# A change to a kernel

A Trainium2 kernel in Tile. Each change is traced through the code before it is run; then its result is given, and at the end why.

## The inputs

From the reference program:

~~~python
D_MODEL = 1024
BATCH = 1
SEQ = 2048
DEPTH = 1
DEC_BATCH = 8
DEC_SEQ = 8
PAST_LEN = 16384
PAGE_SIZE = 128
N_META = 16
D_CONV = D_MODEL
CONV_W = 31
D_POOL = D_MODEL
POOL_WINDOWS = (2, 4, 8, 16)
N_POOL_GROUPS = len(POOL_WINDOWS)
POOL_GC = D_POOL // N_POOL_GROUPS
POOL_MAX = max(POOL_WINDOWS)
D_FF = ((8 * D_MODEL // 3 + 127) // 128) * 128
FFN_CONV_W = 3
D_IN = 2 * D_CONV + D_POOL + 2 * D_MODEL
EPS = 1e-6
kernel_name = "hybrid_conformer_pool_convffn_decoder_step"
_first_inputs = setup_inputs
_narrow_inputs = setup_inputs
~~~

The reference program's inputs, by name, type and shape:

~~~text
x_prompt: float32 [1, 2048, 1024]
x_sample: float32 [8, 8, 1024]
state_conv: float32 [1, 8, 30, 1024]
state_pool: float32 [1, 8, 15, 1024]
state_ffn: float32 [1, 8, 2, 5632]
meta_tokens: float32 [16, 1024]
norm1_g: float32 [1, 1024]
w_in: float32 [1, 1024, 5120]
conv_dw: float32 [1, 31, 1024]
conv_b: float32 [1, 1024]
ln_g: float32 [1, 1024]
ln_b: float32 [1, 1024]
w_conv_out: float32 [1, 1024, 1024]
w_pool: float32 [1, 4, 256, 256]
pool_scale: float32 [1, 1024]
w_out: float32 [1, 1024, 1024]
norm2_g: float32 [1, 1024]
w_up: float32 [1, 1024, 5632]
ffn_dw: float32 [1, 3, 5632]
w_down: float32 [1, 2816, 1024]
final_g: float32 [1024]
~~~

## The kernel

This version passes the check below.

~~~python
import sys
from contextlib import ExitStack
import concourse.bass as bass
import concourse.tile as tile
from concourse import mybir
from concourse._compat import with_exitstack
F32 = mybir.dt.float32
F32R = mybir.dt.float32r
I32 = mybir.dt.int32
AF = mybir.ActivationFunctionType
ALU = mybir.AluOpType
P = 128
D = 1024
KC = D // P
F = 2816
FC = F // P
CW = 31
HC = CW - 1
WINS = (2, 4, 8, 16)
HP = 15
NS = 8
TS = 8
NSAMP = NS * TS
N_META = 16
SEQ = 2048
NP_ALL = N_META + SEQ
EPS = 1e-6
MAGIC = float(0x5F3759DF)
NBLK = 3
SBLK = 1
TOT = NP_ALL + NSAMP
_W = TOT // NBLK // 4 * 4
WIDTHS = [_W + 4 * (i >= NBLK - (TOT - NBLK * _W) // 4) for i in range(NBLK)]
assert sum(WIDTHS) == TOT and all(w % 4 == 0 for w in WIDTHS)
COL0 = [sum(WIDTHS[:i]) for i in range(NBLK)]
NPB = [w - (NSAMP if i == SBLK else 0) for i, w in enumerate(WIDTHS)]
WMAX = max(WIDTHS)
O_N1, O_N2, O_FG, O_CB, O_LG, O_LB, O_PS, O_DW = 0, 8, 16, 24, 32, 40, 48, 56
O_FD = O_DW + KC * CW
O_IC = O_FD + 2 * FC * 3
O_ID = O_IC + 4 * 16
NCST = O_ID + P
S_SLOTS = 52
S_COLS = max(HC + WMAX, WMAX + 2)
W_BUFS = 3
RAW_BUFS = 2
F_GROUPS = (6, 6, 5, 5)
LEAD = 3
SURE = 1
MARGIN = 1.0
LATE = 100.0
AHEAD = 4
RESERVE = 3
SLACK = 0.0
OWN = 3
BOTH, FIRST, SECOND = (0, 1), (0,), (1,)
SPLIT = (FIRST, SECOND)
class Pace:
    def __init__(self):
        self.free = dict(pe=0.0, dve=0.0, act=0.0, pool=0.0, dma=0.0)
        self.log = {}
        self.ring = {}
    @staticmethod
    def span(ap):
        return ap.offset, ap.offset + 1 + sum((n - 1) * s for s, n in ap.ap[1:])
    def over(self, ap):
        lo, hi = self.span(ap)
        return [v for (a, b), v in self.log.get(ap.tensor.name, {}).items() if a < hi and lo < b]
    def ready(self, ap, eng=None):
        return max((v[0][0] + (LATE if v[0][1] != eng else 0.0) for v in self.over(ap)), default=0.0)
    def put(self, eng, cost, outs, ins, late=0.0):
        t = self.free[eng]
        for ap in ins:
            t = max(t, self.ready(ap, eng))
        for ap in outs:
            t = max([t] + [e + (LATE if who != eng else 0.0) for v in self.over(ap) for e, who in v])
        self.free[eng] = t + cost * (MARGIN if eng == "dve" else 1.0)
        for k, aps in enumerate((outs, ins)):
            for ap in aps:
                v = self.log.setdefault(ap.tensor.name, {}).setdefault(self.span(ap), [(0.0, ""), (0.0, "")])
                v[k] = max(v[k], (self.free[eng] + late, eng))
    def alloc(self, tag, bufs, ap):
        ring = self.ring.setdefault(tag, [])
        if len(ring) >= bufs:
            old = self.log.get(ring[-bufs], {})
            end = max((max(v) for v in old.values()), default=(0.0, ""))
            self.log.setdefault(ap.tensor.name, {})[self.span(ap)] = [end, (0.0, "")]
        ring.append(ap.tensor.name)
        return ap
class Unit:
    def __init__(self, w, mm, post, needs, wait):
        self.w, self.mm, self.post, self.needs, self.wait = w, mm, post, needs, wait
        self.joined = False
class Task:
    def __init__(self, name, gen):
        self.name, self.gen, self.done, self.cond, self.start, self.after = name, gen, False, None, 0, ()
@with_exitstack
def trunk(ctx: ExitStack, tc: tile.TileContext, A, O):
    nc = tc.nc
    cpool = ctx.enter_context(tc.tile_pool(name="cpool", bufs=1))
    spool = ctx.enter_context(tc.tile_pool(name="spool", bufs=S_SLOTS))
    wpool = ctx.enter_context(tc.tile_pool(name="wpool", bufs=W_BUFS))
    mpool = ctx.enter_context(tc.tile_pool(name="mpool", bufs=2))
    ppool = ctx.enter_context(tc.tile_pool(name="ppool", bufs=4, space=bass.MemoryType.PSUM))
    pace = Pace()
    uid = [0]
    def nm(s):
        uid[0] += 1
        return f"{s}_{uid[0]}"
    def S(cols, dt=F32, what="s"):
        assert cols <= S_COLS
        t = spool.tile([P, cols], dt, tag="s", name=nm(what))
        held.append(t)
        return t
    held = []
    def room(k):
        def ok():
            held[:] = [t for t in held if sys.getrefcount(t) > 3]
            return len(held) + k <= S_SLOTS - RESERVE
        if not ok():
            yield "room", ok
    def PSUM():
        return pace.alloc("ps", 4, ppool.tile([P, 2, 512], F32, tag="ps", name=nm("ps")))
    def size(ap):
        n = 1
        for d in ap.shape[1:]:
            n *= d
        return n
    def tt(out, a, b, op):
        nc.vector.tensor_tensor(out=out, in0=a, in1=b, op=op)
        pace.put("dve", size(out) / 0.96 + 68, [out], [a, b])
    def stt(out, a, s, b, op0, op1):
        nc.vector.scalar_tensor_tensor(out=out, in0=a, scalar=s, in1=b, op0=op0, op1=op1)
        pace.put("dve", size(out) / 0.96 + (68 if isinstance(s, float) else 129), [out], [a, b])
    def ts(out, a, s1, s2, op0, op1=None):
        if op1 is None:
            nc.vector.tensor_scalar(out=out, in0=a, scalar1=s1, scalar2=None, op0=op0)
        else:
            nc.vector.tensor_scalar(out=out, in0=a, scalar1=s1, scalar2=s2, op0=op0, op1=op1)
        pace.put("dve", size(out) / 1.92 + 130, [out], [a])
    def act(out, a, func, **kw):
        nc.scalar.activation(out, a, func, **kw)
        ptr = sum(not isinstance(v, float) for v in kw.values())
        pace.put("act", size(out) / 1.2 + 93 + 93 * ptr + 51 * (a.space == bass.MemoryType.PSUM), [out], [a])
    def pcopy(out, a):
        nc.gpsimd.tensor_copy(out, a)
        pace.put("pool", 220.0, [out], [a])
    def load(out, src):
        nc.sync.dma_start(out=out, in_=src)
        pace.put("dma", size(out) * P * 4 / 340.0, [out], [], late=2000.0)
    def store(dst, src):
        nc.sync.dma_start(out=dst, in_=src)
        pace.put("dma", size(src) * P * 4 / 340.0, [], [src], late=2000.0)
    def mm(out, lhsT, rhs, start, stop, rate=1.0):
        nc.tensor.matmul(out, lhsT=lhsT, rhs=rhs, start=start, stop=stop)
        pace.put("pe", size(out) * rate / 2.4 + 2.5, [out], [lhsT, rhs])
    def split(src, hi, lo):
        act(hi, src, AF.Copy)
        tt(lo, src, hi.bitcast(F32), ALU.subtract)
    cst = cpool.tile([P, NCST], F32, tag="cst", name="cst")
    half = cpool.tile([P, O_FD - O_LG], F32, tag="half", name="half")
    ones = cpool.tile([P, P], F32, tag="ones", name="ones")
    ahist = cpool.tile([P, KC, HC], F32, tag="ahist", name="ahist")
    phist = cpool.tile([P, KC, HP], F32, tag="phist", name="phist")
    hhist = [cpool.tile([P, KC, 2], F32R, tag=f"hhist{i}", name=f"hhist{i}") for i in range(2)]
    uhist = cpool.tile([P, 2 * FC, 2], F32, tag="uhist", name="uhist")
    def col(o):
        return cst[:, o : o + 1]
    def hcol(o):
        return half[:, o - O_LG : o - O_LG + 1]
    def hw(b):
        return WIDTHS[b] // 2
    def cols(b, ts_):
        return ts_[0] * hw(b), (ts_[-1] + 1) * hw(b)
    def sb(ap, b, ts_):
        c0, c1 = cols(b, ts_)
        return ap[:, c0:c1].rearrange("p (a c) -> p a c", a=len(ts_))
    def ps_of(ps, b, ts_, off=0):
        return ps[:, : len(ts_), off : off + hw(b)]
    R = {}
    wq = []
    wsplits = {}
    wstate = {"load": 0, "split": 0, "done": 0}
    def w_loads():
        while wstate["load"] < min(len(wq), wstate["done"] + RAW_BUFS):
            src, n = wq[wstate["load"]][:2]
            raw = pace.alloc("raw", RAW_BUFS, wpool.tile([P, n], F32, tag="raw", name=nm("raw"), bufs=RAW_BUFS))
            load(raw, src)
            wq[wstate["load"]].append(raw)
            wstate["load"] += 1
    def w_split(i):
        while len(wq[i]) < 3:
            yield "cond", lambda: len(wq[i]) > 2
        n, raw = wq[i][1], wq[i][2]
        wh = pace.alloc("wh", W_BUFS, wpool.tile([P, n], F32R, tag="wh", name=nm("wh")))
        wl = pace.alloc("wl", W_BUFS, wpool.tile([P, n], F32R, tag="wl", name=nm("wl")))
        wq[i].append((wh, wl))
        yield "at", max(pace.ready(wh), pace.ready(raw))
        act(wh, raw, AF.Copy)
        yield at(wh)
        tt(wl, raw, wh.bitcast(F32), ALU.subtract)
        wstate["done"] += 1
        w_loads()
    def w_start(first):
        w_loads()
        while wstate["split"] < min(len(wq), first + LEAD):
            j = wstate["split"]
            wsplits[j] = Task(("w", j), w_split(j))
            wstate["split"] += 1
    def w_ahead(i, first):
        w_start(first)
        for j in sorted(wsplits):
            if j > min(i + SURE, first + LEAD - 1):
                break
            t = wsplits.pop(j)
            while not t.done:
                step(t, True)
    def gemm(ps, w, pairs, rng, woff=0):
        wh, wl = w
        last = len(pairs) - 1
        for k, (xh, xl) in enumerate(pairs):
            w0 = woff + k * P
            for i, (c0, c1) in enumerate(rng):
                o = ps[:, i, : c1 - c0]
                mm(o, wl[:, w0 : w0 + P], xh[:, c0:c1], k == 0, False)
                mm(o, wh[:, w0 : w0 + P], xl[:, c0:c1], False, False)
                mm(o, wh[:, w0 : w0 + P], xh[:, c0:c1], False, k == last)
            yield
    def rng(b, ts_, halo=0):
        h = hw(b)
        return [(t * h, (t + 1) * h + halo) for t in ts_]
    def at(ap):
        return "at", pace.ready(ap)
    def rsums(acc, n):
        ps = PSUM()
        k = 1 if n <= 512 else 2
        for t in range(k):
            mm(ps[:, t, : n // k], ones, acc[:, t * (n // k) : (t + 1) * (n // k)], True, True, 4.0)
        return ps[:, :k, : n // k]
    def rstd_of(src, n):
        acc = yield from sumsq(src, n)
        yield at(acc)
        halves = 1 if n <= 512 else 2
        h = n // halves
        at_ = [(t, c) for t in range(halves) for c in [*range(0, h - P + 1, P)] + [h - P] * (h % P > 0)]
        k = len(at_)
        ps = PSUM()
        for j, (t, c) in enumerate(at_):
            mm(ps[:, 0, j : j + 1], acc[:, t * h + c : t * h + c + P], ones[:, :1], True, True, 64.0)
        del acc
        yield at(ps)
        w = mpool.tile([P, 3, 8], F32, tag="rs", name=nm("rs"), bufs=4)
        v, r, t2 = (w[:, i, :k] for i in range(3))
        ts(v, ps[:, 0, :k], EPS, None, ALU.add)
        ts(r.bitcast(I32), v.bitcast(I32), 1, None, ALU.logical_shift_right)
        ts(r.bitcast(I32), r.bitcast(I32), -1.0, MAGIC, ALU.mult, ALU.add)
        for _ in range(3):
            tt(t2, r, r, ALU.mult)
            stt(t2, t2, -0.5, v, ALU.mult, ALU.mult)
            stt(r, t2, 1.5, r, ALU.add, ALU.mult)
        for j, (t, c) in enumerate(at_):
            mm(ps[:, t, c : c + P], w[:, 1, j : j + 1].to_broadcast([P, P]), cst[:, O_ID : O_ID + P], True, True, 4.0)
        yield at(ps)
        yield from room(1)
        out = S(n)
        act(out.rearrange("p (a c) -> p a c", a=halves), ps[:, :halves, :h], AF.Copy)
        yield at(out)
        return out
    def sumsq(src, n):
        acc, prev = None, None
        for c in range(KC):
            s = yield from src(c)
            yield from room(2 if acc is None else 1)
            q = S(n)
            act(q, s, AF.Square)
            del s
            if prev is not None:
                yield at(q)
                if acc is None:
                    acc = S(n)
                    tt(acc, prev, q, ALU.add)
                else:
                    tt(acc, acc, q, ALU.add)
            prev = q
        return acc
    def x_load(b, c, c0=0, c1=None):
        c1 = WIDTHS[b] if c1 is None else c1
        x = S(c1 - c0)
        load(x, A["x"][c, :, COL0[b] + c0 : COL0[b] + c1])
        return x
    def staggered(first):
        prev = None
        for c in range(KC + 1):
            cur = None
            if c < KC:
                cur = first(c)
                if not isinstance(cur, tuple):
                    cur = yield from cur
            if prev:
                x, hi, lo = prev
                yield at(hi)
                tt(lo, x, hi.bitcast(F32), ALU.subtract)
                del x, hi, lo
            prev = cur
            yield
    def norm1_first(ts_):
        c0, c1 = cols(0, ts_)
        xs = [x_load(0, c, c0, c1) for c in range(KC)]
        yield at(xs[0])
        def src(c):
            yield
            return xs[c]
        r = yield from rstd_of(src, c1 - c0)
        if ts_[0] == 0:
            R["h", 0] = [(S(WIDTHS[0], F32R), S(WIDTHS[0], F32R)) for _ in range(KC)]
        def first(c):
            stt(xs[c], xs[c], col(O_N1 + c), r, ALU.mult, ALU.mult)
            act(R["h", 0][c][0][:, c0:c1], xs[c], AF.Copy)
            return xs[c], *(x[:, c0:c1] for x in R["h", 0][c])
        yield from staggered(first)
    def norm1_rstd(b):
        W = WIDTHS[b]
        yield from room(3)
        xs = [x_load(b, c) for c in range(2)]
        def src(c):
            x = xs.pop(0)
            if c + 2 < KC:
                xs.append(x_load(b, c + 2))
            yield at(x)
            return x
        R["rstd1", b] = yield from rstd_of(src, W)
    def h_make(b, last):
        while ("rstd1", b) not in R:
            yield "cond", lambda: ("rstd1", b) in R
        W, r = WIDTHS[b], R["rstd1", b]
        xs = []
        h = []
        R["h", b] = h
        def first(c):
            while len(xs) + c < min(c + AHEAD, KC):
                yield from room(1)
                xs.append(x_load(b, len(xs) + c))
            x = xs.pop(0)
            yield at(x)
            stt(x, x, col(O_N1 + c), r, ALU.mult, ALU.mult)
            yield from room(2)
            hi, lo = S(W, F32R), S(W, F32R)
            act(hi, x, AF.Copy)
            h.append((hi, lo))
            return x, hi, lo
        yield from staggered(first)
        if last:
            del R["rstd1", b]
    def past(b, key, c, rows, src, bufs):
        if NPB[b] == WIDTHS[b]:
            return None
        def pre():
            t = mpool.tile([P, NS, rows + TS], F32, tag=key, name=nm(key), bufs=bufs)
            load(t, A[src][c])
            R[key, c] = t
        return pre
    def gate_post(b, c, ts_, ps):
        if ts_[0] == 0:
            R["t", b, c] = S(WIDTHS[b])
        act(sb(R["t", b, c], b, ts_), ps_of(ps, b, ts_), AF.Tanh, scale=0.5)
        yield
    def value_post(b, c, ts_, ps):
        n, h, t = NPB[b], hw(b), R["t", b, c]
        if ts_[0] == 0:
            a = S(HC + n)
            pcopy(a[:, :HC], ahist[:, c, :])
            R["a", b, c] = [a, None, 0]
        a = R["a", b, c][0]
        if n == WIDTHS[b]:
            stt(sb(a[:, HC:], b, ts_), sb(t, b, ts_), 1.0, ps_of(ps, b, ts_), ALU.add, ALU.mult)
        else:
            s = R.pop(("sa", c))
            stt(a[:, HC : HC + h], t[:, :h], 1.0, ps[:, 0, :h], ALU.add, ALU.mult)
            stt(a[:, HC + h : HC + n], t[:, h:n], 1.0, ps[:, 1, : n - h], ALU.add, ALU.mult)
            new = t[:, n:].rearrange("p (a c) -> p a c", a=NS)
            stt(new, new, 1.0, ps[:, 1, n - h : h].rearrange("p (a c) -> p a c", a=NS), ALU.add, ALU.mult)
            ts(s[:, :, HC:], new, 0.5, None, ALU.mult)
            store(O["conv_s"][c], s)
            R["a", b, c][1] = s
        if ts_[-1] == 1:
            pcopy(ahist[:, c, :], a[:, n : n + HC])
            R["a", b, c][2] = 1
            del R["t", b, c]
        yield
    def conv_pair(b, c):
        n = NPB[b]
        both = []
        for cc in (c, c + 1):
            while R.get(("a", b, cc), (0, 0, 0))[2] == 0:
                yield "cond", lambda cc=cc: R.get(("a", b, cc), (0, 0, 0))[2]
        yield from room(2)
        for cc in (c, c + 1):
            a, s, _ = R.pop(("a", b, cc))
            cv = S(WIDTHS[b])
            R["cv", b, cc] = cv
            both.append((cc, a, s, cv))
            k = CW - 1
            act(cv[:, :n], a[:, k : k + n], AF.Identity, scale=hcol(O_DW + cc * CW + k), bias=col(O_CB + cc))
            if s is not None:
                o = cv[:, n:].rearrange("p (a c) -> p a c", a=NS)
                act(o, s[:, :, k : k + TS], AF.Identity, scale=col(O_DW + cc * CW + k), bias=col(O_CB + cc))
            yield at(cv)
        for k in range(CW - 1):
            for cc, a, s, cv in both:
                stt(cv[:, :n], a[:, k : k + n], hcol(O_DW + cc * CW + k), cv[:, :n], ALU.mult, ALU.add)
                yield
            for cc, a, s, cv in both:
                if s is not None:
                    o = cv[:, n:].rearrange("p (a c) -> p a c", a=NS)
                    stt(o, s[:, :, k : k + TS], col(O_DW + cc * CW + k), o, ALU.mult, ALU.add)
    def conv_norm(b):
        W = WIDTHS[b]
        def sums(c):
            if c % 2 == 0:
                yield from conv_pair(b, c)
            yield
            return R["cv", b, c]
        acc = None
        for c in range(KC):
            cv = yield from sums(c)
            if c == 1:
                yield from room(1)
                acc = S(W)
                tt(acc, R["cv", b, 0], cv, ALU.add)
            elif c:
                tt(acc, acc, cv, ALU.add)
        yield at(acc)
        ps = rsums(acc, W)
        del acc
        yield at(ps)
        yield from room(1)
        mu = S(W)
        act(mu.rearrange("p (a c) -> p a c", a=2), ps, AF.Copy)
        def src(c):
            if c == 0:
                yield at(mu)
            cv = R["cv", b, c]
            tt(cv, cv, mu, ALU.subtract)
            yield
            return cv
        R["rstd", b] = yield from rstd_of(src, W)
    def silu(b):
        while ("rstd", b) not in R:
            yield "cond", lambda: ("rstd", b) in R
        W, r = WIDTHS[b], R.pop(("rstd", b))
        R["s", b] = []
        stage = {}
        for c in range(KC + 2):
            if c < KC:
                yield from room(3)
                cv = R.pop(("cv", b, c))
                tt(cv, cv, r, ALU.mult)
                t = S(W)
                act(t, cv, AF.Tanh, scale=hcol(O_LG + c), bias=hcol(O_LB + c))
                act(cv, cv, AF.Identity, scale=hcol(O_LG + c), bias=hcol(O_LB + c))
                stage[c] = (cv, t)
                del cv, t
            if 0 < c <= KC:
                cv, t = stage.pop(c - 1)
                yield at(cv)
                stt(t, t, 1.0, cv, ALU.add, ALU.mult)
                hi, lo = S(W, F32R), S(W, F32R)
                act(hi, t, AF.Copy)
                stage[c - 1] = (t, hi, lo)
                del cv, t, hi, lo
            if c > 1:
                t, hi, lo = stage.pop(c - 2)
                yield at(hi)
                tt(lo, t, hi.bitcast(F32), ALU.subtract)
                R["s", b].append((hi, lo))
                del t, hi, lo
            yield
    def pool_post(b, c, ps):
        W, h, n = WIDTHS[b], hw(b), NPB[b]
        samp = n != W
        g = c // 2
        u = S(HP + n)
        pcopy(u[:, :HP], phist[:, c, :])
        if samp:
            us = R.pop(("su", c))
            act(u[:, HP : HP + h], ps[:, 0, :h], AF.Copy)
            act(u[:, HP + h : HP + n], ps[:, 1, : n - h], AF.Copy)
            act(us[:, :, HP:], ps[:, 1, n - h : h].rearrange("p (a c) -> p a c", a=NS), AF.Copy)
            store(O["pool_s"][c], us)
        else:
            act(sb(u[:, HP:], b, BOTH), ps_of(ps, b, BOTH), AF.Copy)
        pcopy(phist[:, c, :], u[:, n : n + HP])
        yield at(u)
        def window(u):
            cur, step, L = u, 1, u.shape[-1]
            while step < WINS[g]:
                if len(u.shape) == 2:
                    nxt = S(L)
                else:
                    nxt = mpool.tile(list(u.shape), F32, tag="pu2", name=nm("uw"), bufs=2)
                lo = 2 * step - 1
                tt(nxt[..., lo:L], cur[..., lo:L], cur[..., lo - step : L - step], ALU.add)
                cur, step = nxt, 2 * step
            return cur
        cur = window(u)
        pf = S(W)
        inv = 1.0 / WINS[g]
        stt(pf[:, :n], cur[:, HP : HP + n], inv, u[:, HP : HP + n], ALU.mult, ALU.subtract)
        if samp:
            cs = window(us)
            o = pf[:, n:].rearrange("p (a c) -> p a c", a=NS)
            stt(o, cs[:, :, HP:], inv, us[:, :, HP:], ALU.mult, ALU.subtract)
        if b == 0:
            e = mpool.tile([P, 16], F32, tag="e", name=nm("e"), bufs=2)
            tt(e, cur[:, HP : HP + 16], cst[:, O_IC + 16 * g : O_IC + 16 * g + 16], ALU.mult)
            tt(pf[:, :16], e, u[:, HP : HP + 16], ALU.subtract)
        hi, lo = S(W, F32R), S(W, F32R)
        act(hi, pf, AF.Copy)
        yield at(hi)
        tt(lo, pf, hi.bitcast(F32), ALU.subtract)
        R["p", b, c] = (hi, lo)
    def wp_post(b, c, ps):
        q = S(WIDTHS[b])
        act(sb(q, b, BOTH), ps_of(ps, b, BOTH), AF.Copy, scale=hcol(O_PS + c))
        R["pb", b, c] = q
        yield
    def gb_post(b, c, ps):
        t = S(WIDTHS[b])
        act(sb(t, b, BOTH), ps_of(ps, b, BOTH), AF.Tanh, scale=0.5)
        yield at(t)
        q = R["pb", b, c]
        stt(q, t, 1.0, q, ALU.add, ALU.mult)
    def ga_post(b, c, ps):
        t = S(WIDTHS[b])
        act(sb(t, b, BOTH), ps_of(ps, b, BOTH), AF.Tanh, scale=0.5)
        R["ta", b, c] = t
        yield
    def co_post(b, c, ps):
        W = WIDTHS[b]
        t, q = R.pop(("ta", b, c)), R.pop(("pb", b, c))
        stt(sb(t, b, BOTH), sb(t, b, BOTH), 1.0, ps_of(ps, b, BOTH), ALU.add, ALU.mult)
        stt(q, t, 0.5, q, ALU.mult, ALU.add)
        hi, lo = S(W, F32R), S(W, F32R)
        act(hi, q, AF.Copy)
        yield at(hi)
        tt(lo, q, hi.bitcast(F32), ALU.subtract)
        R.setdefault(("m", b), []).append((hi, lo))
    def x_again(b):
        for c in range(KC):
            R["x1", b, c] = x_load(b, c)
        yield
    def add_post(b, c, ts_, ps, key):
        x = R["x1", b, c]
        tt(sb(x, b, ts_), sb(x, b, ts_), ps_of(ps, b, ts_), ALU.add)
        if key:
            for t in ts_:
                R[key, b, t] = c + 1
        yield
    def x_part(b, ts_, key):
        c0, c1 = cols(b, ts_)
        def src(c):
            ok = lambda: all(R.get((key, b, t), 0) > c for t in ts_)
            while not ok():
                yield "cond", ok
            x = R["x1", b, c][:, c0:c1]
            yield at(x)
            return x
        return src
    def norm2(b, ts_):
        W, n = WIDTHS[b], NPB[b]
        c0, c1 = cols(b, ts_)
        r = yield from rstd_of(x_part(b, ts_, "x1n"), c1 - c0)
        if ts_[0] == 0:
            R["h2", b] = []
        def first(c):
            yield from room(3)
            t = S(c1 - c0)
            stt(t, R["x1", b, c][:, c0:c1], col(O_N2 + c), r, ALU.mult, ALU.mult)
            if ts_[0] == 0:
                pair = S(W + 2, F32R), S(W + 2, F32R)
                for i in range(2):
                    pcopy(pair[i][:, :2], hhist[i][:, c, :])
                R["h2", b].append(pair)
            hi, lo = (x[:, 2 + c0 : 2 + c1] for x in R["h2", b][c])
            act(hi, t, AF.Copy)
            return t, hi, lo
        yield from staggered(first)
        if ts_[-1] == 1 and b + 1 < NBLK:
            for c in range(KC):
                for i in range(2):
                    pcopy(hhist[i][:, c, :], R["h2", b][c][i][:, n : n + 2])
    def up_conv(b, m, ts_, ps, t):
        W, h, n = WIDTHS[b], hw(b), NPB[b]
        w = [col(O_FD + 3 * m + k) for k in range(3)]
        o = sb(t, b, ts_)
        act(o, ps_of(ps, b, ts_, 2), AF.Copy, scale=w[2])
        samp = n != W and ts_[-1] == 1
        if samp:
            us = R.pop(("sf", m))
            new = ps[:, len(ts_) - 1, 2 + n - h : 2 + h].rearrange("p (a c) -> p a c", a=NS)
            act(us[:, :, 2:], new, AF.Copy)
        yield at(t)
        stt(o, ps_of(ps, b, ts_, 1), w[1], o, ALU.mult, ALU.add)
        stt(o, ps_of(ps, b, ts_, 0), w[0], o, ALU.mult, ALU.add)
        if samp:
            o = t[:, n:].rearrange("p (a c) -> p a c", a=NS)
            ts(o, us[:, :, 2:], w[2], None, ALU.mult)
            stt(o, us[:, :, 1 : 1 + TS], w[1], o, ALU.mult, ALU.add)
            stt(o, us[:, :, 0:TS], w[0], o, ALU.mult, ALU.add)
            store(O["ffn_s"][m], us)
        if b == NBLK - 1 and ts_[-1] == 1:
            act(uhist[:, m, :], ps[:, len(ts_) - 1, n - h : 2 + n - h], AF.Copy)
    def v_post(b, f, ts_, ps):
        if ts_[0] == 0:
            R["v", b, f] = S(WIDTHS[b])
        yield from up_conv(b, f, ts_, ps, R["v", b, f])
    def g_post(b, f, ts_, ps):
        if ts_[0] == 0:
            R["g", b, f] = S(WIDTHS[b])
            R["f", b, f] = S(WIDTHS[b], F32R), S(WIDTHS[b], F32R)
        t, v = R["g", b, f], R["v", b, f]
        yield from up_conv(b, FC + f, ts_, ps, t)
        c0, c1 = cols(b, ts_)
        t, v = t[:, c0:c1], v[:, c0:c1]
        act(t, t, AF.Gelu_apprx_tanh)
        yield at(t)
        tt(v, v, t, ALU.mult)
        hi, lo = (x[:, c0:c1] for x in R["f", b, f])
        act(hi, v, AF.Copy)
        yield at(hi)
        tt(lo, v, hi.bitcast(F32), ALU.subtract)
        if ts_[-1] == 1:
            del R["v", b, f], R["g", b, f]
    def final(b, ts_):
        c0, c1 = cols(b, ts_)
        r = yield from rstd_of(x_part(b, ts_, "x2n"), c1 - c0)
        for c in range(KC):
            x = R["x1", b, c][:, c0:c1]
            stt(x, x, col(O_FG + c), r, ALU.mult, ALU.mult)
            store(O["y"][c, :, COL0[b] + c0 : COL0[b] + c1], x)
            if ts_[-1] == 1:
                del R["x1", b, c]
            yield
    units = []
    tasks = {}
    order = []
    mark = {}
    def W(src):
        wq.append([src, src.shape[1]])
        return len(wq) - 1
    def join(first):
        for u in units[first + 1 :]:
            u.joined = True
    def add_task(name, gen, start=0, after=()):
        tasks[name] = t = Task(name, gen)
        t.start, t.after = start, after
        order.append(t)
    def std_unit(w, pairs, b, ts_, post, needs=(), wait=False, halo=0, pre=None, drop=None):
        box = []
        def mmf(w):
            if pre:
                pre()
            ps = PSUM()
            box.append(ps)
            yield from gemm(ps, w, pairs(), rng(b, ts_, halo))
            if drop:
                del R[drop]
        def after():
            ps = box.pop()
            yield at(ps)
            yield from post(ps)
        units.append(Unit(w, mmf, after, needs, wait))
    def gate(b, c, w, nd, ts_=BOTH):
        std_unit(w, lambda: R["h", b], b, ts_, lambda ps: gate_post(b, c, ts_, ps), nd)
    def value(b, c, w, nd, ts_=BOTH, drop=False):
        std_unit(
            w, lambda: R["h", b], b, ts_, lambda ps: value_post(b, c, ts_, ps), nd,
            pre=past(b, "sa", c, HC, "st_conv", 8), drop=("h", b) if drop else None,
        )
    def w_gate(c):
        return W(A["w_in"][KC + c])
    def w_value(c):
        return W(A["w_in"][c])
    def G_first(own):
        halves = [(("h1", 0, FIRST),), (("h1", 0, SECOND),)]
        ws = [w_gate(0), w_value(0), w_gate(1)]
        for ts_, nd in zip(SPLIT, halves):
            i = len(units)
            gate(0, 0, ws[0], nd, ts_)
            value(0, 0, ws[1], nd, ts_)
            gate(0, 1, ws[2], nd, ts_)
            join(i)
        n0, n1 = halves[1], (("h1", 1),)
        value(0, 1, w_value(1), n0)
        for c in range(2, KC):
            both = c >= own
            w = w_gate(c)
            gate(0, c, w, n0)
            if both:
                gate(1, c, w, n1)
            w = w_value(c)
            value(0, c, w, n0)
            if both:
                value(1, c, w, n1)
        for c in range(own):
            gate(1, c, w_gate(c), n1)
            value(1, c, w_value(c), n1, drop=c == own - 1)
    def G(b, nd):
        i = len(units)
        gate(b, 0, w_gate(0), nd)
        value(b, 0, w_value(0), nd)
        gate(b, 1, w_gate(1), nd)
        join(i)
        value(b, 1, w_value(1), nd)
        for c in range(2, KC):
            gate(b, c, w_gate(c), nd)
            value(b, c, w_value(c), nd, drop=c == KC - 1)
    def in_unit(b, part, c, post, nd, pre=None, drop=None):
        std_unit(
            W(A["w_in"][part * KC + c]), lambda: R["h", b], b, BOTH, lambda ps: post(b, c, ps), nd, pre=pre, drop=drop
        )
    def PG(b, nd, ga):
        def zp(c):
            in_unit(b, 2, c, pool_post, nd, past(b, "su", c, HP, "st_pool", 3))
        def wp(g):
            box = []
            def mmf(w):
                for d in range(2):
                    ps = PSUM()
                    box.append(ps)
                    yield from gemm(ps, w, [R["p", b, 2 * g + k] for k in range(2)], rng(b, BOTH), d * 2 * P)
                for k in range(2):
                    del R["p", b, 2 * g + k]
            def post():
                for d in range(2):
                    yield from wp_post(b, 2 * g + d, box.pop(0))
            units.append(Unit(W(A["w_pool"][g]), mmf, post, nd, True))
        i = len(units)
        zp(0)
        zp(1)
        zp(2)
        if b:
            join(i)
        zp(3)
        for g in range(4):
            if g == 2:
                mark["mid", b] = len(units)
            if 0 < g < 3:
                zp(2 * g + 2)
                zp(2 * g + 3)
            elif g and ga:
                in_unit(b, 3, 0, ga_post, nd)
                in_unit(b, 3, 1, ga_post, nd)
            wp(g)
            for c in (2 * g, 2 * g + 1):
                in_unit(b, 4, c, gb_post, nd)
        if ga:
            for c in range(2, KC):
                in_unit(b, 3, c, ga_post, nd, drop=("h", b) if c == KC - 1 else None)
    def C(b, nd, ga):
        mark["C", b] = len(units)
        for c in range(KC):
            if ga:
                in_unit(b, 3, c, ga_post, nd, drop=("h", b) if c == KC - 1 else None)
            std_unit(
                W(A["w_co"][c]), lambda: R["s", b], b, BOTH, lambda ps, c=c: co_post(b, c, ps), (("s", b),),
                drop=("s", b) if c == KC - 1 else None,
            )
            if not ga and c == 2:
                join(mark["C", b])
    def WO(b, parts):
        mark["WO", b] = len(units)
        for ts_ in parts:
            for c in range(KC):
                std_unit(
                    W(A["w_out"][c]), lambda: R["m", b], b, ts_,
                    lambda ps, c=c, ts_=ts_: add_post(b, c, ts_, ps, "x1n"), (("x", b),), wait=c == 0,
                    drop=("m", b) if ts_ == parts[-1] and c == KC - 1 else None,
                )
    def up(b, m, w, nd, ts_=BOTH):
        f = m % FC
        std_unit(
            w, lambda: R["h2", b], b, ts_, lambda ps: (g_post if m >= FC else v_post)(b, f, ts_, ps), nd, halo=2,
            pre=past(b, "sf", m, 2, "st_ffn", 4) if ts_[-1] == 1 else None,
            drop=("h2", b) if m == 2 * FC - 1 and ts_[-1] == 1 else None,
        )
    def w_up(m):
        return W(A["w_up"][m])
    def DN(b, f0, f1, parts=(BOTH,)):
        for ts_ in parts:
            for c in range(KC):
                def after(ps, c=c, ts_=ts_):
                    yield from add_post(b, c, ts_, ps, "x2n" if f1 == FC else None)
                    if c == KC - 1 and ts_[-1] == 1:
                        for f in range(f0, f1):
                            del R["f", b, f]
                std_unit(
                    W(A["w_dn"][c][:, f0 * P : f1 * P]), lambda: [R["f", b, f] for f in range(f0, f1)],
                    b, ts_, after, (), c == 0,
                )
    def FF(b, parts, last_parts):
        ws = [w_up(0), w_up(FC), w_up(1)]
        for ts_ in parts:
            i = len(units)
            for m, w in zip((0, FC, 1), ws):
                up(b, m, w, (("h2", b, ts_),), ts_)
            join(i)
        nd = (("h2", b, parts[-1]),)
        f0, pend = 0, None
        for gs in F_GROUPS:
            for f in range(f0, f0 + gs):
                if f > 1:
                    up(b, f, w_up(f), nd)
                if f:
                    up(b, FC + f, w_up(FC + f), nd)
                if f == f0 and pend:
                    DN(b, *pend)
                    pend = None
            pend = (f0, f0 + gs)
            f0 += gs
        mark["up_end", b] = len(units)
        DN(b, *pend, last_parts)
    G_first(OWN)
    PG(0, (("h1", 0, SECOND),), True)
    parts = {0: SPLIT, NBLK - 1: SPLIT}
    for b in range(NBLK):
        if b:
            PG(b, (("h1b", b),), False)
        C(b, (("h1b", b),), b > 0)
        WO(b, parts.get(b, (BOTH,)))
        if 0 < b < NBLK - 1:
            mark["G", b + 1] = len(units)
            G(b + 1, (("h1", b + 1),))
        FF(b, parts.get(b, (BOTH,)), SPLIT if b == NBLK - 1 else (BOTH,))
    add_task(("h1", 0, FIRST), norm1_first(FIRST))
    add_task(("h1", 0, SECOND), norm1_first(SECOND))
    for b in range(NBLK):
        if b + 1 < NBLK:
            add_task(("r1", b + 1), norm1_rstd(b + 1), mark["WO", b] if b else 0)
            add_task(("h1", b + 1), h_make(b + 1, False), mark["WO", b] if b else 0, [("r1", b + 1)])
        if b == 0:
            add_task(("cv", 0), conv_norm(0))
        add_task(("s", b), silu(b), mark["mid", b] if b else mark["C", 0] - 2, [("cv", b)])
        add_task(("x", b), x_again(b), mark["WO", b])
        for ts_ in parts.get(b, (BOTH,)):
            add_task(("h2", b, ts_), norm2(b, ts_))
        for ts_ in SPLIT if b == NBLK - 1 else (BOTH,):
            add_task(("y", b, ts_), final(b, ts_))
        if b + 1 < NBLK:
            add_task(("h1b", b + 1), h_make(b + 1, True), mark["up_end", b], [("r1", b + 1)])
            add_task(("cv", b + 1), conv_norm(b + 1))
    now = {"i": 0}
    def step(t, force=False):
        if not force and t.cond is not None and t.cond[0] != "at" and not t.cond[1]():
            return False
        t.cond = None
        try:
            y = next(t.gen)
        except StopIteration:
            t.done = True
            return True
        t.cond = y
        if force and y is not None and y[0] == "cond" and not y[1]():
            raise RuntimeError(f"{t.name} can't be forced")
        return True
    posts = []
    def wait(t):
        return t.cond[1] if t.cond is not None and t.cond[0] == "at" else 0.0
    def under_way():
        posts[:] = [t for t in posts if not t.done]
        for j in [j for j in wsplits if wsplits[j].done]:
            del wsplits[j]
        return posts + [wsplits[j] for j in sorted(wsplits)] + [t for t in order if not t.done and t.start <= now["i"]]
    def force(name):
        t = tasks[name]
        for other in t.after:
            force(other)
        free = pace.free
        while not t.done:
            if wait(t) <= free["dve"]:
                step(t, True)
                continue
            live = [o for o in under_way() if o is not t]
            if any(wait(o) <= free["dve"] and step(o) for o in live):
                continue
            o = min([t] + [o for o in live if free["dve"] < wait(o)], key=wait)
            free["dve"] = wait(o)
            step(o, o is t)
    def flush(keep):
        while len(posts) > keep:
            t = posts.pop(0)
            while not t.done:
                step(t, True)
    def drip():
        free = pace.free
        while free["dve"] < free["pe"] - SLACK:
            live = under_way()
            if any(wait(t) <= free["dve"] and step(t) for t in live):
                continue
            soon = [t for t in live if free["dve"] < wait(t) < free["pe"] - SLACK]
            if not soon:
                break
            t = min(soon, key=wait)
            free["dve"] = wait(t)
            step(t)
    with tc.manual_schedule():
        nc.gpsimd.memset(ones, 1.0 / D)
        w_start(0)
        step(tasks["h1", 0, FIRST], True)
        load(cst, A["cst"])
        step(tasks["h1", 0, SECOND], True)
        act(half, cst[:, O_LG:O_FD], AF.Copy, scale=0.5)
        nc.gpsimd.memset(ahist, 0.0)
        nc.gpsimd.memset(phist, 0.0)
        for i in range(2):
            nc.gpsimd.memset(hhist[i].bitcast(F32), 0.0)
        oldest = [u.w for u in units]
        for i in reversed(range(len(units) - 1)):
            oldest[i] = min(oldest[i], oldest[i + 1])
        i = 0
        while i < len(units):
            now["i"] = i
            e = i + 1
            while e < len(units) and units[e].joined:
                e += 1
            group = units[i:e]
            needs = [name for u in group for name in u.needs]
            flush(0 if group[0].wait or any(not tasks[name].done for name in needs) else 1)
            if i == 0:
                force(needs[0])
            w_ahead(max(u.w for u in group), oldest[i])
            for name in needs:
                force(name)
            turns = [u.mm(wq[u.w][3]) for u in group]
            while turns:
                turns = [t for t in turns if next(t, turns) is not turns]
            for u in group:
                posts.append(Task("post", u.post()))
            drip()
            i = e
        flush(0)
        for t in order:
            force(t.name)
        o = mpool.tile([P, KC, HC], F32, tag="aho", name="aho", bufs=1)
        act(o, ahist, AF.Copy, scale=0.5)
        store(O["conv_p"], o)
        store(O["pool_p"], phist)
        store(O["ffn_p"], uhist)
_OUTS = {
    "y": (KC, P, TOT),
    "conv_p": (P, KC, HC),
    "pool_p": (P, KC, HP),
    "ffn_p": (P, 2 * FC, 2),
    "conv_s": (KC, P, NS, HC + TS),
    "pool_s": (KC, P, NS, HP + TS),
    "ffn_s": (2 * FC, P, NS, 2 + TS),
}
def kernel(**inputs):
    import numpy as np
    import concourse.bacc as bacc
    from concourse.bass_utils import run_bass_kernel_spmd
    I = {k: np.asarray(v) for k, v in inputs.items()}
    def cols(v):
        return v.reshape(-1, P).T
    def wtiles(w):
        k, n = w.shape
        return np.ascontiguousarray(w.reshape(k // P, P, n // P, P).transpose(2, 1, 0, 3)).reshape(n // P, P, k)
    def state(s, new):
        b, r, c = s.shape
        out = np.zeros((c // P, P, b, r + new), s.dtype)
        out[:, :, :, :r] = s.transpose(2, 0, 1).reshape(c // P, P, b, r)
        return out
    prompt = np.concatenate([I["meta_tokens"], I["x_prompt"][0]], axis=0)
    samp = I["x_sample"].reshape(NSAMP, D)
    cut = sum(NPB[: SBLK + 1])
    x = np.concatenate([prompt[:cut], samp, prompt[cut:]], axis=0)
    icnt = np.zeros((4, 16), np.float32)
    for g, w in enumerate(WINS):
        icnt[g] = np.float32(1.0) / np.minimum(np.arange(16) + 1, w).astype(np.float32)
    cst = np.concatenate(
        [
            cols(I["norm1_g"][0]), cols(I["norm2_g"][0]), cols(I["final_g"]), cols(I["conv_b"][0]),
            cols(I["ln_g"][0]), cols(I["ln_b"][0]), cols(I["pool_scale"][0]),
            I["conv_dw"][0].reshape(CW, KC, P).transpose(2, 1, 0).reshape(P, KC * CW),
            I["ffn_dw"][0].reshape(3, 2 * FC, P).transpose(2, 1, 0).reshape(P, 2 * FC * 3),
            np.broadcast_to(icnt.reshape(1, 64), (P, 64)),
            np.eye(P, dtype=np.float32),
        ],
        axis=1,
    )
    arrays = {
        "x": x.T.reshape(KC, P, TOT),
        "cst": cst,
        "w_in": wtiles(I["w_in"][0]),
        "w_co": wtiles(I["w_conv_out"][0]),
        "w_out": wtiles(I["w_out"][0]),
        "w_up": wtiles(I["w_up"][0]),
        "w_dn": wtiles(I["w_down"][0]),
        "w_pool": I["w_pool"][0].reshape(4, 2, P, 2, P).transpose(0, 2, 3, 1, 4).reshape(4, P, 4 * P),
        "st_conv": state(I["state_conv"][0], TS),
        "st_pool": state(I["state_pool"][0], TS),
        "st_ffn": state(I["state_ffn"][0], TS),
    }
    arrays = {k: np.ascontiguousarray(v) for k, v in arrays.items()}
    nc = bacc.Bacc("TRN2", target_bir_lowering=False, num_devices=1)
    A = {k: nc.dram_tensor(f"in_{k}", v.shape, mybir.dt.from_np(v.dtype), kind="ExternalInput").ap() for k, v in arrays.items()}
    O = {k: nc.dram_tensor(f"out_{k}", s, F32, kind="ExternalOutput").ap() for k, s in _OUTS.items()}
    with tile.TileContext(nc) as tc:
        trunk(tc, A, O)
    r = run_bass_kernel_spmd(nc, [{f"in_{k}": v for k, v in arrays.items()}], core_ids=[0])
    o = {k: np.asarray(r.results[0][f"out_{k}"]).reshape(s) for k, s in _OUTS.items()}
    y = o["y"].reshape(D, TOT).T
    yp = np.concatenate([y[N_META:cut], y[cut + NSAMP :]], axis=0)[None]
    ys = y[cut : cut + NSAMP].reshape(NS, TS, D)
    def tail_p(t):
        p, c, r_ = t.shape
        return np.ascontiguousarray(t.transpose(2, 1, 0)).reshape(1, 1, r_, c * p)
    def tail_s(t, rows):
        c, p, b, r_ = t.shape
        return np.ascontiguousarray(t[:, :, :, r_ - rows :].transpose(2, 3, 0, 1)).reshape(1, b, rows, c * p)
    return (
        np.ascontiguousarray(yp), np.ascontiguousarray(ys),
        tail_p(o["conv_p"]), tail_p(o["pool_p"]), tail_p(o["ffn_p"]),
        tail_s(o["conv_s"], HC), tail_s(o["pool_s"], HP), tail_s(o["ffn_s"], 2),
    )
~~~

## The check

Each version is built for the chip and then run in the instruction-level simulator with its race detector on. The run must end, and the outputs must be finite and agree with the reference within bounds. A version can fail by a data race, a semaphore race, a deadlock, NaN or inf, wrong values, a read of memory that it has not written, or a refusal by the build. The simulator fills memory that was never written with NaN and refuses most reads of bytes that still belong to an earlier tile. Tile gives a tile its slot at its first write; tiles of one tag take their slots in the order in which the code first writes them, while other ready work may be reordered; a deadlock over slots is found when the kernel is built.

## Change 1, to the kernel above

~~~diff
--- before.py
+++ after.py
@@ -27,7 +27,7 @@
 EPS = 1e-6
 MAGIC = float(0x5F3759DF)
 NBLK = 3
-SBLK = 1
+SBLK = 2
 TOT = NP_ALL + NSAMP
 _W = TOT // NBLK // 4 * 4
 WIDTHS = [_W + 4 * (i >= NBLK - (TOT - NBLK * _W) // 4) for i in range(NBLK)]
@@ -42,17 +42,18 @@
 NCST = O_ID + P
 S_SLOTS = 52
 S_COLS = max(HC + WMAX, WMAX + 2)
-W_BUFS = 3
+W_BUFS = 4
 RAW_BUFS = 2
 F_GROUPS = (6, 6, 5, 5)
-LEAD = 3
-SURE = 1
+LEAD = 4
+SURE = 2
 MARGIN = 1.0
 LATE = 100.0
 AHEAD = 4
 RESERVE = 3
 SLACK = 0.0
 OWN = 3
+POOL_ORDER = (1, 0, 3, 2)
 BOTH, FIRST, SECOND = (0, 1), (0,), (1,)
 SPLIT = (FIRST, SECOND)
 class Pace:
@@ -249,7 +250,7 @@
             mm(ps[:, 0, j : j + 1], acc[:, t * h + c : t * h + c + P], ones[:, :1], True, True, 64.0)
         del acc
         yield at(ps)
-        w = mpool.tile([P, 3, 8], F32, tag="rs", name=nm("rs"), bufs=4)
+        w = mpool.tile([P, 3, 8], F32, tag="rs", name=nm("rs"), bufs=3)
         v, r, t2 = (w[:, i, :k] for i in range(3))
         ts(v, ps[:, 0, :k], EPS, None, ALU.add)
         ts(r.bitcast(I32), v.bitcast(I32), 1, None, ALU.logical_shift_right)
@@ -374,45 +375,59 @@
         if n == WIDTHS[b]:
             stt(sb(a[:, HC:], b, ts_), sb(t, b, ts_), 1.0, ps_of(ps, b, ts_), ALU.add, ALU.mult)
         else:
-            s = R.pop(("sa", c))
+            s = R["sa", c]
             stt(a[:, HC : HC + h], t[:, :h], 1.0, ps[:, 0, :h], ALU.add, ALU.mult)
             stt(a[:, HC + h : HC + n], t[:, h:n], 1.0, ps[:, 1, : n - h], ALU.add, ALU.mult)
             new = t[:, n:].rearrange("p (a c) -> p a c", a=NS)
             stt(new, new, 1.0, ps[:, 1, n - h : h].rearrange("p (a c) -> p a c", a=NS), ALU.add, ALU.mult)
             ts(s[:, :, HC:], new, 0.5, None, ALU.mult)
             store(O["conv_s"][c], s)
-            R["a", b, c][1] = s
+            R["a", b, c][1] = 1
         if ts_[-1] == 1:
             pcopy(ahist[:, c, :], a[:, n : n + HC])
             R["a", b, c][2] = 1
             del R["t", b, c]
         yield
+    def sample_conv(c):
+        ok = lambda: R.get(("a", SBLK, c), (0, 0, 0))[1]
+        while not ok():
+            yield "cond", ok
+        s = R.pop(("sa", c))
+        o = mpool.tile([P, NS, TS], F32, tag="sc", name=nm("sc"), bufs=KC)
+        k = CW - 1
+        act(o, s[:, :, k : k + TS], AF.Identity, scale=col(O_DW + c * CW + k), bias=col(O_CB + c))
+        odd = mpool.tile([P, NS, TS], F32, tag="sc2", name=nm("sc2"), bufs=2)
+        ts(odd, s[:, :, 1 : 1 + TS], col(O_DW + c * CW + 1), None, ALU.mult)
+        yield at(o)
+        for k in [0, *range(2, CW - 1)]:
+            acc = odd if k % 2 else o
+            stt(acc, s[:, :, k : k + TS], col(O_DW + c * CW + k), acc, ALU.mult, ALU.add)
+            if k % 2:
+                yield
+        tt(o, o, odd, ALU.add)
+        R["sc", c] = o
     def conv_pair(b, c):
         n = NPB[b]
         both = []
         for cc in (c, c + 1):
-            while R.get(("a", b, cc), (0, 0, 0))[2] == 0:
-                yield "cond", lambda cc=cc: R.get(("a", b, cc), (0, 0, 0))[2]
+            ok = lambda cc=cc: R.get(("a", b, cc), (0, 0, 0))[2] and (n == WIDTHS[b] or ("sc", cc) in R)
+            while not ok():
+                yield "cond", ok
         yield from room(2)
         for cc in (c, c + 1):
-            a, s, _ = R.pop(("a", b, cc))
+            a = R.pop(("a", b, cc))[0]
             cv = S(WIDTHS[b])
             R["cv", b, cc] = cv
-            both.append((cc, a, s, cv))
+            both.append((cc, a, cv))
             k = CW - 1
             act(cv[:, :n], a[:, k : k + n], AF.Identity, scale=hcol(O_DW + cc * CW + k), bias=col(O_CB + cc))
-            if s is not None:
-                o = cv[:, n:].rearrange("p (a c) -> p a c", a=NS)
-                act(o, s[:, :, k : k + TS], AF.Identity, scale=col(O_DW + cc * CW + k), bias=col(O_CB + cc))
+            if n != WIDTHS[b]:
+                act(cv[:, n:].rearrange("p (a c) -> p a c", a=NS), R.pop(("sc", cc)), AF.Copy)
             yield at(cv)
         for k in range(CW - 1):
-            for cc, a, s, cv in both:
+            for cc, a, cv in both:
                 stt(cv[:, :n], a[:, k : k + n], hcol(O_DW + cc * CW + k), cv[:, :n], ALU.mult, ALU.add)
                 yield
-            for cc, a, s, cv in both:
-                if s is not None:
-                    o = cv[:, n:].rearrange("p (a c) -> p a c", a=NS)
-                    stt(o, s[:, :, k : k + TS], col(O_DW + cc * CW + k), o, ALU.mult, ALU.add)
     def conv_norm(b):
         W = WIDTHS[b]
         def sums(c):
@@ -675,7 +690,7 @@
     def value(b, c, w, nd, ts_=BOTH, drop=False):
         std_unit(
             w, lambda: R["h", b], b, ts_, lambda ps: value_post(b, c, ts_, ps), nd,
-            pre=past(b, "sa", c, HC, "st_conv", 8), drop=("h", b) if drop else None,
+            pre=past(b, "sa", c, HC, "st_conv", 3), drop=("h", b) if drop else None,
         )
     def w_gate(c):
         return W(A["w_in"][KC + c])
@@ -721,7 +736,7 @@
         )
     def PG(b, nd, ga):
         def zp(c):
-            in_unit(b, 2, c, pool_post, nd, past(b, "su", c, HP, "st_pool", 3))
+            in_unit(b, 2, c, pool_post, nd, past(b, "su", c, HP, "st_pool", 2))
         def wp(g):
             box = []
             def mmf(w):
@@ -736,19 +751,20 @@
                     yield from wp_post(b, 2 * g + d, box.pop(0))
             units.append(Unit(W(A["w_pool"][g]), mmf, post, nd, True))
         i = len(units)
-        zp(0)
-        zp(1)
-        zp(2)
+        order_ = POOL_ORDER
+        zs = [c for g in order_ for c in (2 * g, 2 * g + 1)]
+        for k in range(3):
+            zp(zs[k])
         if b:
             join(i)
-        zp(3)
-        for g in range(4):
-            if g == 2:
+        zp(zs[3])
+        for k, g in enumerate(order_):
+            if k == 2:
                 mark["mid", b] = len(units)
-            if 0 < g < 3:
-                zp(2 * g + 2)
-                zp(2 * g + 3)
-            elif g and ga:
+            if 0 < k < 3:
+                zp(zs[2 * k + 2])
+                zp(zs[2 * k + 3])
+            elif k and ga:
                 in_unit(b, 3, 0, ga_post, nd)
                 in_unit(b, 3, 1, ga_post, nd)
             wp(g)
@@ -781,7 +797,7 @@
         f = m % FC
         std_unit(
             w, lambda: R["h2", b], b, ts_, lambda ps: (g_post if m >= FC else v_post)(b, f, ts_, ps), nd, halo=2,
-            pre=past(b, "sf", m, 2, "st_ffn", 4) if ts_[-1] == 1 else None,
+            pre=past(b, "sf", m, 2, "st_ffn", 3) if ts_[-1] == 1 else None,
             drop=("h2", b) if m == 2 * FC - 1 and ts_[-1] == 1 else None,
         )
     def w_up(m):
@@ -848,7 +864,10 @@
             add_task(("y", b, ts_), final(b, ts_))
         if b + 1 < NBLK:
             add_task(("h1b", b + 1), h_make(b + 1, True), mark["up_end", b], [("r1", b + 1)])
-            add_task(("cv", b + 1), conv_norm(b + 1))
+            if b + 1 == SBLK:
+                for c in range(KC):
+                    add_task(("sc", c), sample_conv(c))
+            add_task(("cv", b + 1), conv_norm(b + 1), after=[("sc", c) for c in range(KC)] if b + 1 == SBLK else ())
     now = {"i": 0}
     def step(t, force=False):
         if not force and t.cond is not None and t.cond[0] != "at" and not t.cond[1]():
@@ -894,7 +913,8 @@
     def drip():
         free = pace.free
         while free["dve"] < free["pe"] - SLACK:
-            live = under_way()
+            live = under_way() if free["act"] < free["pe"] else posts + [wsplits[j] for j in sorted(wsplits)]
+            live = [t for t in live if not t.done]
             if any(wait(t) <= free["dve"] and step(t) for t in live):
                 continue
             soon = [t for t in live if free["dve"] < wait(t) < free["pe"] - SLACK]
@@ -941,7 +961,7 @@
         flush(0)
         for t in order:
             force(t.name)
-        o = mpool.tile([P, KC, HC], F32, tag="aho", name="aho", bufs=1)
+        o = S(KC * HC).rearrange("p (a c) -> p a c", a=KC)
         act(o, ahist, AF.Copy, scale=0.5)
         store(O["conv_p"], o)
         store(O["pool_p"], phist)
~~~

### Trace

1. The diff, hunk by hunk.
 - `SBLK` 1→2: moves the 64 sample columns to block 2; changes `NPB`, `cut`.
 - `W_BUFS` 4, `LEAD` 4, `SURE` 2: tags `wh`, `wl` and the split lead. `POOL_ORDER` is new.
 - `rs` bufs 4→3.
 - `value_post` keeps `R["sa", c]` and sets flag [1]. New `sample_conv` uses tags `sc` (8) and `sc2` (2). `conv_pair` copies `sc`.
 - `sa` bufs 8→3, `su` bufs 3→2, `sf` bufs 4→3.
 - `PG` walks groups in the order 1, 0, 3, 2.
 - Tasks `("sc", c)`, with `after` on `cv`.
 - `drip` drops ordered tasks when `act` is ahead of `pe`.
 - `aho` becomes an `s` tile of 240 columns.

2. Shapes. TOT = 2064 + 64 = 2128; `_W` = 708 and 4 columns remain, so WIDTHS = 708, 708, 712. NPB = 708, 708, 648 and hw(2) = 356. Samples occupy columns 648..712, which are 292..356 of the second half, so `ps[:, 1, n - h : h]` is ps[:, 1, 292:356], 64 columns. On the host cut = 2064, `prompt[cut:]` is empty, and `y[N_META:cut]` gives 2048 rows. Consistent.

3. Block 2 runs the first units of FF in halves. Does the sample path survive that? With `SECOND`, `new = ps[:, 0, 2 + 292 : 358]`; rng with halo 2 writes 358 columns, so all are written. `pre` exists only when `ts_[-1] == 1`, matching the `samp` test. `uhist` takes ps columns 292:294, which stand for positions 646 and 647, the last prompt positions. Closed.

4. Space, per partition in bytes, padded to 32. `s`: 52 × 2976 = 154752. `wh` + `wl`: 8 × 4096 = 32768. `raw`: 8192. Constants: cst 2528, half 1056, ones 512, ahist 960, phist 480, hhist 128, uhist 352, together 6016. mpool: rs 288, sa 3648, su 1472, pu2 1472, sf 960, sc 2048, sc2 512, e 128, together 10528. The total is 212256. The Trainium skill's SBUF page gives about 208 KiB usable. It fits by about 580 bytes.

5. `sample_conv` arithmetic. `o` starts with tap 30 plus bias; `odd` starts with tap 1; the loop covers 0 and 2..29, odd taps into `odd`. All 31 taps occur once, and the sum is taken at the end. The s rows HC.. are written by `ts(s[:, :, HC:], ...)` before flag [1] is set. `conv_pair` waits for `("sc", cc) in R`, so the copy has a written source. Closed.

6. Pool order. `zs` = 2, 3, 0, 1, 6, 7, 4, 5. At k = 0, `wp(1)` reads R["p", b, 2] and R["p", b, 3], made by zs[0], zs[1]. At k = 1 it adds zs[4], zs[5] = 6, 7 and runs `wp(0)`, from 0, 1. At k = 2 it adds 4, 5 and runs `wp(3)` from 6, 7; k = 3 runs `wp(2)` from 4, 5. Each pair exists beforehand, and `g = c // 2` keys window and weight by channel. Closed.

7. `sf` with 3 slots. FF(2) joins m = 0, FC, 1 for `SECOND`: three `pre` calls before any post, three slots. The next unit is preceded by `flush(1)`, so the tile being replaced (m = 0) already has its reads and its store emitted. Closed.

8. `sa` with 3 slots. Group gate 0, value 0, gate 1 loads sa[0]; value 3 loads sa[3] into the slot of sa[0]. Is `sample_conv(0)` emitted by then? Nothing forces it; only `drip` (or another task's `force`) steps it, behind norm2 of block 1 in `order`. Four units of about 7 µs of PE time separate the two, against about 6 µs of DVE work for one sample. It is likely met, but not guaranteed by a line. Left as possible.

9. `su` with 2 slots. `PG(2)` has b nonzero, and after the first three `zp` units runs `join(i)`, so units i+1 and i+2 are joined: one group of three. All three have `pre` = `past(2, "su", c, HP, "st_pool", 2)`, live because NPB[2] = 648 differs from 712. In block 1 it is now None, so block 2 is where this matters.

10. Emission of that group: `turns = [u.mm(wq[u.w][3]) for u in group]`, then `next` on each in turn. First round: unit 0 runs `pre()`, loading su for channel 2 (slot 0), and its first matmuls; unit 1 loads su for channel 3 (slot 1); unit 2 loads su for channel 0, a third tile of a two-slot tag. Posts are appended only after all turns end. So when the third load is emitted, no user of the first su tile after its load has been emitted: not `act(us[:, :, HP:], ...)`, not `window(us)`, not `store(O["pool_s"][c], us)`.

11. Can the third load get its slot anyway? It needs the first tile released, hence its store finished. `load` and `store` both use `nc.sync.dma_start`, and under `tc.manual_schedule()` the code lays out its own order. The third load stands ahead of `store(O["pool_s"][2], us)` on the sync queue. The load waits for that store's tile, and the store waits behind the load. PE is not the blocker: `w_ahead` forces the group's weights before the matmuls. The cycle is two instructions on one queue. The passing code had 3 slots for exactly this group of three.

12. Could the store be hoisted before the load? That needs the scheduler to pull other ready work forward despite the manual schedule; the printed lines do not show it doing so. The `room` and `force` machinery, which avoids running out of slots by emission order, points the other way.

13. Remaining places. `wh`/`wl` with 4 slots and LEAD 4: splits reach at most first + 3, four slots. `aho` as an `s` tile of 240 columns is under 742. In `sc2`, a third sample starting while two wait `at(o)` would need a backlog of three; unlikely.

14. Forecast: the third `su` load in block 2's first joined pool group should find both slots held, with the freeing store behind it on the sync queue, on every pass through that code. The build should find a deadlock over slots. The weaker `sa` risk in step 8 is of the same kind.

Verdict before the run: it deadlocks (chance of passing: 17 in 100).

### Result

The version deadlocked.

~~~text
DeadlockException: Deadlock detected!
Tile su_2064_18631 (needed by I-18632, InstDMACopy from kernel.py::150) is waiting for a slot of tag 'su' of pool 'mpool' (bufs=2); all of that tag's slots are held by su_2060_18613, su_2062_18622.
Tile ps_2108_18938 (needed by I-18939, InstMatmult from kernel.py::156) is waiting for a slot of tag 'ps' of pool 'ppool' (bufs=4); all of that tag's slots are held by ps_2065_18633, ps_2067_18769, ps_2091_18834, ps_2107_18925.
If the tiles on a line above must be live at the same time, raise bufs= for their tag or give some of them another tag.
  line 1028, in kernel: with tile.TileContext(nc) as tc:
~~~

## Trying a fix

Steps 9 to 11 found it: `su_2064_18631` is the group's third tile, behind `su_2060_18613` and `su_2062_18622`; its load I-18632 precedes their stores. The blocked `ps` line likely follows. One repair is to emit one post before the third load; a third slot would need more space.

~~~diff
--- before.py
+++ after.py
@@ -754,9 +754,11 @@
         order_ = POOL_ORDER
         zs = [c for g in order_ for c in (2 * g, 2 * g + 1)]
-        for k in range(3):
+        lead = 2 if b == SBLK else 3
+        for k in range(lead):
             zp(zs[k])
         if b:
             join(i)
-        zp(zs[3])
+        for k in range(lead, 4):
+            zp(zs[k])
         for k, g in enumerate(order_):
             if k == 2:
~~~

With two joined units, `flush(1)` emits the first post and its store before the third load. Block 1 keeps its emission, so `sa` should again get past `G(2)`. Space is unchanged: `half` is 1088 bytes, not step 4's 1056, so the total is 212288, and a third `su` slot of 736 would exceed the about 208 KiB. What remains is a hidden fault in later code, such as `s` slots in block 2; that weighs moderately. Chance of passing: 75 in 100.

The patched version passed the check.

The run confirms that two joined units fit the two `su` slots in the build and simulator; the patched version was not run on a chip. The patch cures the fault for the check and keeps every line of the change except the two that lay out the first four `zp` units. It gives up the interleaving of block 2's third pool unit with the first two. `sf` has three slots for three joined loads: no spare, but no mend needed.

## Why change 1 failed

The rule, from the code and the message: under `tc.manual_schedule()` a tile's first write waits for a slot, and the wait cannot end when an instruction that must free the slot stands behind that write on the same queue, or waits for one that does. Here both are on `nc.sync`: the third `su` load stands ahead of the stores of the two tiles that hold the slots. A wait for a last user that can still run on another queue is not a deadlock. `mmf` calls `pre()` in the first round of `turns`, and the posts run after the group. Before the change, the three joined units that load `su` had `"st_pool", 3`, one slot for each.

On a chip. The build stops while the instructions are being ordered, so no program exists and nothing reaches a chip.

The trace in hindsight. Steps 9 to 11 decided it. Step 4 is miscounted in one term: `half` has `O_FD - O_LG` = 272 columns, which is 1088 bytes and not 1056, so the constants come to 6048, the total to 212288 and the margin to about 540 bytes; it still fits. Step 8's doubt is settled by the message, which lists no `sa` tile as waiting although `G(2)` comes before `PG(2)`, and by the patched version, which keeps `sa` at 3 and passes. Step 12's guess about hoisting is settled by the message. Step 13's `sc2` doubt is settled likewise: the patched version passes with its two slots.

To carry over. When a change lowers `bufs` of a tag loaded in a unit's `pre`, or moves the block where that `pre` is live, count the units joined into one group there, and the earlier post with a tile of that tag that `flush(1)` may still hold back: all the group's loads are emitted before any post of that group. If they outnumber the slots, look whether an instruction that must free a slot, here the post's store, stands behind the load on its queue or waits for something that does.
